# A change to a kernel

A Trainium2 kernel in Tile. Each change is traced through the code before it is run; then its result is given, and at the end why.

## The inputs

From the reference program:

~~~python
D_MODEL = 1024
BATCH = 1
SEQ = 256
DEPTH = 2
CHUNK = 64
Q_BLOCK = 128
N_GROUPS = 4
GROUP_WIDTH = D_MODEL // N_GROUPS
D_MIX = N_GROUPS * GROUP_WIDTH
HEAD_DIM = 64
N_HEADS_G = GROUP_WIDTH // HEAD_DIM
DIFF_D = HEAD_DIM // 2
Q_LORA = 256
KV_LORA = 128
QK_NOPE = 64
QK_ROPE = 32
V_HEAD = HEAD_DIM
ROPE_THETA = 10000.0
IDX_HEADS = 8
IDX_DIM = 32
TOPK_MAX = 256
BAND_CHUNKS = 8
REL_CLIP = 128
D_FF = 2816
N_EXPERTS = 8
TOP_K = 2
D_FF_EXPERT = 3584
N_DENSE = (DEPTH + 1) // 2
N_MOE = DEPTH // 2
EPS = 1e-6
IN_LAYOUT = (
    ('a_q', N_HEADS_G * 2 * DIFF_D), ('a_k', N_HEADS_G * 2 * DIFF_D), ('a_v', N_HEADS_G * 2 * DIFF_D),
    ('b_qd', Q_LORA), ('b_kvd', KV_LORA), ('b_kr', QK_ROPE),
    ('c_q', GROUP_WIDTH), ('c_k', GROUP_WIDTH), ('c_v', GROUP_WIDTH),
    ('c_qi', IDX_HEADS * IDX_DIM), ('c_ki', IDX_DIM), ('c_wi', IDX_HEADS),
    ('d_q', GROUP_WIDTH), ('d_k', GROUP_WIDTH), ('d_v', GROUP_WIDTH),
)
DEPTH_2 = 1
N_HEADS_NA = 8
GRID_W = 64
def setup_inputs(seed=0):
    out = dict(first_inputs(seed))
    for name, value in second_inputs(seed + 1).items():
        if name != "x":
            out[name + "_2"] = value
    return out
def setup_inputs(seed=0):
    import zlib
    import numpy as np
    out = dict(_drawn_inputs(seed))
    spreads = {}
    factors = {'mla_q_norm_g': 8.0, 'band_rel_bias': 2.978, 'ffn2_post_g_2': 3.524}
    for name, (base, spread) in spreads.items():
        noise = np.random.default_rng([zlib.crc32(name.encode()), seed]).standard_normal(out[name].shape)
        drawn = base * np.exp(spread * noise) if base else spread * noise
        out[name] = jnp.asarray(drawn.astype(out[name].dtype))
    for name, factor in factors.items():
        out[name] = (out[name] * factor).astype(out[name].dtype)
    return out
~~~

## The kernel

This version passes the check below. Parts that the changes do not touch are left out, as marked.

~~~python
import math
from contextlib import ExitStack
import concourse.bass as bass
import concourse.tile as tile
from concourse import mybir
from concourse._compat import with_exitstack
F32 = mybir.dt.float32
F32R = mybir.dt.float32r
BF16 = mybir.dt.bfloat16
I32 = mybir.dt.int32
AF = mybir.ActivationFunctionType
ALU = mybir.AluOpType
AX = mybir.AxisListType
D = 1024
T = 128
# ... lines 16 to 20 left out
NE = 8
# ... lines 22 to 38 left out
MOE_EXTRA = 3
# ... lines 40 to 62 left out
OFFS = {}
for _k, _p in PLANS.items():
# ... lines 65 to 68 left out
    OFFS[_k] = (_l, _o)
# ... lines 70 to 79 left out
def kernel_body(ctx: ExitStack, tc: tile.TileContext, a: dict, out: bass.AP):
    nc = tc.nc
    PS = bass.MemoryType.PSUM
    sml = ctx.enter_context(tc.tile_pool(name="sml", bufs=1))
    per = ctx.enter_context(tc.tile_pool(name="per", bufs=1))
    stp = ctx.enter_context(tc.tile_pool(name="stp", bufs=STAGES))
    spl = ctx.enter_context(tc.tile_pool(name="spl", bufs=PAIRS))
    wk = ctx.enter_context(tc.tile_pool(name="wk", bufs=2))
    psum = ctx.enter_context(tc.tile_pool(name="psum", bufs=4, space=PS))
    dram = ctx.enter_context(tc.tile_pool(name="dram", bufs=2, space=bass.MemoryType.DRAM))
    def hps(name="hps"):
        return psum.tile([T, 512], F32, tag="h", name=name, bufs=2)
    def pps(name="pps"):
        return psum.tile([T, 512], F32, tag="pj", name=name, bufs=2)
    def aps(name="aps"):
        return psum.tile([T, 512], F32, tag="acc", name=name)
# ... lines 96 to 117 left out
    def wload(key, flat, i, base=0, pool=None, tag="st"):
        k0, nk, c0, c1 = PLANS[key][i]
        w = c1 - c0
        o = base + OFFS[key][0][i]
        if pool is None:
            pool = stp
            if extra["pool"] is not None:
                if extra["n"] % (STAGES + extra["bufs"]) >= STAGES:
                    pool, tag = extra["pool"], "sx"
                extra["n"] += 1
        st = pool.tile([T, 2048], F32, tag=tag, name=tag, bufs=extra["bufs"] if tag == "sx" else None)
        nc.sync.dma_start(st[:, :nk * w], flat[o:o + T * nk * w].rearrange("(p f) -> p f", p=T))
        return st, nk, w
    def stages(pool, bufs=0):
# ... lines 132 to 135 left out
    def pair(pool=None, pre=""):
        into, tags, bufs = pool or spl, (pre + "hi", pre + "lo"), None
# ... lines 138 to 142 left out
    def wsplit(ld, pool=None, pre="", late=False, after=None, into=None, at=0):
        st, nk, w = ld
        hi, lo = into or pair(pool, pre)
        rest = []
        step = max(n for n in (1, 2, 4) if n * w <= (1024 if hold["n"] < FINE else wide["step"]))
        for k in range(0, nk, step):
            s = slice(k * w, min(k + step, nk) * w)
            d = slice(at + s.start, at + s.stop)
            c = nc.scalar.copy(hi[:, d], st[:, s])
            rest.append((lo[:, d], st[:, s], hi[:, d].bitcast(F32)))
            if late:
                continue
            d = nc.vector.tensor_tensor(*rest.pop(), op=ALU.subtract)
            for first, last, ops in hold["ops"]:
                if first <= hold["n"] < last:
                    behind(c, ops[0])
                    behind(d, ops[1])
            hold["n"] += min(step, nk) * w
            if after is not None:
                behind(c, after[0])
                behind(d, after[1])
        res = [(hi[:, s:s + w], lo[:, s:s + w]) for s in range(at, at + nk * w, w)]
        if not late:
            return res
        def finish():
            for r in rest:
                nc.vector.tensor_tensor(*r, op=ALU.subtract)
            return res
        return finish
# ... lines 172 to 279 left out
    def row_rstd(t, k, after=None):
# ... lines 281 to 286 left out
    def ada_steps(l, sec, on_pe=(), pool=None):
        base = l * OFFS["ada"][1]
# ... lines 289 to 292 left out
        p = [aps(f"adp{h}") for h in range(2)] if on_pe else None
        first = True
        for kg in range(4):
            st, _, _ = wload("ada", a["ada"], 4 * sec + kg, base=base)
# ... lines 297 to 346 left out
        row = wk.tile([T, D], F32, tag="row", name="row", bufs=2)
        later(nc.scalar.dma_start(row, a["rows"][r:r + 1, :].to_broadcast([T, D])))
        return row
    def project(hT, key, flat, bi, base=0, lead=False):
        p = [pps(f"pj{t}") for t in range(2)]
        if lead:
            lds = [wload(key, flat, 2 * bi + kg, base=base) for kg in range(2)]
            ws = [wsplit(ld) for ld in lds]
# ... lines 355 to 359 left out
        for kg in range(2):
            ld = wload(key, flat, 2 * bi + kg, base=base)
            w = ld[2]
            ws = wsplit(ld)
# ... lines 364 to 368 left out
    def out_proj(oT, flat, base, post):
        acc = [[pps(f"o0{n}") for n in range(2)], None]
        ws = {}
        def step(kg, t):
            if kg not in ws:
                ws[kg] = [wsplit(wload("w_out", flat, kg * 2 + n, base=base)) for n in range(2)]
            if acc[t] is None:
                acc[t] = [aps(f"o{t}{n}") for n in range(2)]
# ... lines 377 to 390 left out
    def normed_residual(row, scale=1.0, each=None):
# ... lines 392 to 402 left out
    def dense_ffn(hT, w1, w3, w2, post, hook=None, r=None, start=None):
        with ExitStack() as es:
            fp = es.enter_context(tc.tile_pool(name="ffp", bufs=2, reuse_waits="tile"))
            widen(es.enter_context(tc.tile_pool(name="ffq", bufs=1, reuse_waits="tile")), FFN_PAIRS)
            es.callback(widen)
            stages(es.enter_context(tc.tile_pool(name="ffx", bufs=FFN_EXTRA, reuse_waits="tile")), FFN_EXTRA)
            es.callback(stages, None)
            if start is None:
                acc = [[aps(f"fo{t}{n}") for n in range(2)] for t in range(2)]
# ... lines 412 to 422 left out
            for b in range(nb + 1):
                gT = [None, None]
                if b < nb:
                    w = FF_BLOCKS[b][1] - FF_BLOCKS[b][0]
                    hs, g = [], []
                    def gate(t, p):
# ... lines 429 to 443 left out
                    if b == 0 and start is not None:
                        lds = {(wi, kg): wload("f1", flat, kg) for kg in range(2) for wi, flat in enumerate((w1, w3))}
                        p = {(t, wi): aps(f"ff{wi}{t}") for t in range(2) for wi in range(2)}
                        for kg in range(2):
                            start(kg)
                            hl = pair()
                            ws = [wsplit(lds[wi, kg], into=hl, at=wi * 4 * w) for wi in range(2)]
# ... lines 451 to 454 left out
                        for t in range(2):
                            gate(t, p[t, 0])
                            value(t, p[t, 1])
                        acc = [[aps(f"fo{t}{n}") for n in range(2)] for t in range(2)]
                    elif b == 0:
                        ws = {}
                        for t in range(2):
                            for wi, flat in enumerate((w1, w3)):
# ... lines 463 to 465 left out
                                for kg in range(2):
                                    if t == 0:
                                        ws[wi, kg] = wsplit(wload("f1", flat, kg), into=hl, at=kg * 4 * w)
                                    up(p, t, kg, ws[wi, kg])
                                (value if wi else gate)(t, p)
                    else:
                        for wi, flat in enumerate((w1, w3)):
                            p = [pps(f"ff{wi}{t}") for t in range(2)]
                            for kg in range(2):
                                ws = wsplit(wload("f1", flat, 2 * b + kg))
# ... lines 476 to 481 left out
                            for t in range(2):
                                (value if wi else gate)(t, p[t])
                else:
                    gT = [transposes(b - 1, prev, t) for t in range(2)]
                if prev is not None:
                    last = b == nb
                    ws = []
                    if last:
                        ws = [wsplit(wload("f2", w2, 2 * (b - 1) + n)) for n in range(2)]
# ... lines 491 to 493 left out
                    for t, n in order:
                        if n == len(ws):
                            ws.append(wsplit(wload("f2", w2, 2 * (b - 1) + n)))
# ... lines 497 to 505 left out
    def softmax(t, nk, hs, logits, bias, lg):
        nh = len(hs)
        nm = small([T, nh], name="nm", bufs=3)
        sm = small([T, nh], name="sme", bufs=3)
        rc = small([T, nh], name="rc", bufs=3)
        for i, h in enumerate(hs):
            nc.vector.tensor_tensor_reduce(lg[:, i, :nk], logits(h), bias(h), op0=ALU.add, op1=ALU.min,
                                           scale=-1.0, scalar=3e38, accum_out=nm[:, i:i + 1])
            nc.scalar.activation(lg[:, i, :nk], lg[:, i, :nk], AF.Exp, bias=nm[:, i:i + 1], scale=-1.0,
# ... lines 515 to 567 left out
    def mix1(l, hT, hook, post):
        base = l * OFFS["w_in"][1]
        with tc.tile_pool(name="ap", bufs=1, reuse_waits="tile") as ap:
# ... lines 571 to 583 left out
            def nat(bi, w, tag="nat", pad=512):
                p = project(hT, "w_in", a["w_in"], bi, base=base, lead=bi == 4 and l > 0)
# ... lines 586 to 622 left out
            def pair_logits(t, qT, kb):
                nk = NK[t]
                cache = {}
                def f(h):
                    hp, i = divmod(h, 2)
                    if hp not in cache:
                        p = aps("lgp")
# ... lines 630 to 640 left out
            def finish(t, ch, lg, rc, v):
                nk = NK[t]
                po = aps("po")[:, :256].rearrange("p (h e) -> p h e", h=4)
# ... lines 644 to 659 left out
            def head_unit(t, ch, logits, bias, v, pre=None):
                nk = NK[t]
                st = {}
                def S():
                    lg = lgt()
                    if pre is not None:
                        pre(lg)
# ... lines 667 to 692 left out
            def a_unit(t, c):
# ... lines 694 to 696 left out
                def S():
                    cache = {}
                    def alog(i):
                        k = i // per_b
                        if k not in cache:
                            p = aps("alg")
# ... lines 703 to 710 left out
                def P():
                    lg, rc = st["lg"], st["rc"]
                    if c == 0:
                        poa[t] = aps("poa")[:, :256].rearrange("p (h e) -> p h e", h=4), small([T, 4], name=f"ra{t}")
# ... lines 715 to 756 left out
            for t in range(2):
# ... lines 758 to 762 left out
                for c in range(2):
                    nh = 512 // nk
                    for g0 in range(0, 4, nh):
                        p = aps("isc")
# ... lines 767 to 783 left out
            ust = stp.tile([T, 2048], F32, tag="st", name="ust")
# ... lines 785 to 838 left out
            def b_logits(t):
                def make():
                    nk = NK[t]
                    cache = {}
                    def blog(h):
                        hp, i = divmod(h, 2)
                        if hp not in cache:
                            cache[hp] = aps("blg")
# ... lines 847 to 857 left out
            def c_unit(t):
                nk = NK[t]
                def pre(lg):
                    for h in range(4):
                        nc.vector.tensor_tensor(lg[:, h, :nk], alibi(t, h), sels[t][:, :nk], op=ALU.add)
                return head_unit(t, 4, lambda: pair_logits(t, qTc, kbc), lambda lg: (lambda h: lg[:, h, :nk]),
                                 lambda h, kc: c2[kc][:, h * 64:(h + 1) * 64], pre)
# ... lines 865 to 869 left out
            dbias = stp.tile([T, 2048], F32, tag="st", name="dbias")
# ... lines 871 to 874 left out
            step = out_proj(oT, a["w_out"], l * OFFS["w_out"][1], post)
# ... lines 876 to 889 left out
    def moe_pick(mp, rnd, e, t, posm, yh, yl, ps=None, oh=None, match=True):
        ps = ps or [hps("gat") for _ in range(2)]
        o = mp.tile([T, T], F32R, tag=f"oh{t}", name="oh")
        pcol = posm[t][:, e:e + 1]
        if rnd:
# ... lines 895 to 899 left out
        if match:
            for n in range(2):
                moe_match(t, n, yh, yl, ps, oh)
        return ps, oh
    def moe_match(t, n, yh, yl, ps, oh):
        for i, src in enumerate((yh[t], yl[t])):
            nc.tensor.matmul(ps[n], oh[t], src[:, n * 512:(n + 1) * 512], start=t + i == 0, stop=t + i == 2)
    def moe_turn(mp, rnd, ps, oh, tp=None, xg=None, keep=False):
        xg = xg or mp.tile([T, D], F32, tag="xg", name="xg", bufs=1)
        tag, bufs = ("y", 2) if rnd else ("hT", 4)
# ... lines 910 to 912 left out
        def step(i):
# ... lines 914 to 927 left out
            rt["end"] = last
# ... lines 929 to 938 left out
    def moe_gather(mp, rnd, e, posm, yh, yl, tp=None):
        ps, oh = moe_pick(mp, rnd, e, 0, posm, yh, yl)
        ps, oh = moe_pick(mp, rnd, e, 1, posm, yh, yl, ps, oh)
        step = moe_turn(mp, rnd, ps, oh, tp)
# ... lines 943 to 945 left out
    def moe_slots(pool, posm, yd):
        sel, gate = rt["sel"], rt["gate"]
        zero = small([T, 9], I32, name="zslot", bufs=1)
        nc.vector.memset(zero, 0)
        tab = dram.tile([T * 9, 1], I32, name="slots")
# ... lines 951 to 954 left out
        for t in range(2):
            ok = small([T, 8], name="pok")
            nc.vector.scalar_tensor_tensor(ok, posm[t], 128.0, sel[t], op0=ALU.is_le, op1=ALU.mult)
            v = small([T, 8], name="pv")
            nc.vector.scalar_tensor_tensor(v, posm[t], 8.0, erow, op0=ALU.mult, op1=ALU.add)
# ... lines 960 to 975 left out
            nc.vector.scalar_tensor_tensor(v, posm[t], 7.0, erow7, op0=ALU.mult, op1=ALU.add)
            nc.vector.tensor_tensor(v, v, ok, op=ALU.mult)
            nc.vector.tensor_tensor(ok, ok, gate[t], op=ALU.mult)
# ... lines 979 to 988 left out
        lst = sml.tile([T, NE], I32, name="plist")
        nc.gpsimd.dma_start(lst, tab[0:T * NE, :].rearrange("(p f) o -> p (f o)", p=T))
# ... lines 991 to 994 left out
        return xg
    def moe_combine(t, pick, od, grow, pool):
        get, w = pick
        if t == 0:
            g = [wk.tile([T, D], F32, tag="y", name="ycomb", bufs=2) for _ in range(2)]
        else:
            g = [pool.tile([T, D], F32, tag=f"yc{i}", name="ycomb", bufs=1) for i in range(2)]
        for i in range(2):
            nc.gpsimd.indirect_dma_start(g[i], None, od[:, :],
                                         bass.IndirectOffsetOnAxis(ap=get[:, i:i + 1], axis=0))
        def add():
            f = nc.vector.tensor_scalar(g[0], g[0], w[:, 0:1], None, op0=ALU.mult)
            nc.vector.scalar_tensor_tensor(g[0], g[1], w[:, 1:2], g[0], op0=ALU.mult, op1=ALU.add)
            nc.vector.tensor_tensor(g[0], g[0], grow, op=ALU.mult)
            nc.vector.tensor_tensor(x[t], x[t], g[0], op=ALU.add)
            return f
        return add
    def moe_pass(mp, gp, rnd, gate, posm, yh, yl, grow, ld_fn, split_fn, first=None, yd=None):
        nb = len(FFE_BLOCKS)
        def gather(e):
            return moe_gather(gp, rnd, e, posm, yh, yl, mp if rnd else None)
        def scatter(e, acc, ohT):
            for n in range(2):
                sl = slice(n * 512, n * 512 + 512)
                eh = mp.tile([T, 512], F32R, tag="gh", name="eyh")
                el = mp.tile([T, 512], F32R, tag="gl", name="eyl")
                split_to(eh, el, acc[n])
                for t in range(2):
                    p = hps("sct")
                    nc.tensor.matmul(p, ohT[:, t * T:(t + 1) * T], eh, start=True, stop=False)
                    nc.tensor.matmul(p, ohT[:, t * T:(t + 1) * T], el, start=False, stop=True)
                    nc.vector.scalar_tensor_tensor(p, p, gate[t][:, e:e + 1], grow[:, sl],
                                                   op0=ALU.mult, op1=ALU.mult)
                    nc.vector.tensor_tensor(x[t][:, sl], p, x[t][:, sl], op=ALU.add)
        od = None if rnd else dram.tile([T * (NE - 1), D], F32, name="eod")
        def keep(e, acc):
            ey = wk.tile([T, D], F32, tag="y", name="ey", bufs=2)
            for n in range(2):
                nc.scalar.copy(halves(ey)[n], acc[n])
            nc.scalar.dma_start(od.rearrange("(p f) d -> p f d", p=T)[:, e, :], ey)
        def transposes(g):
            p = hps("egt")
            for j in range(4):
                nc.tensor.transpose(p[:, j * T:(j + 1) * T], g[:, j * T:(j + 1) * T], ident)
            gh = mp.tile([T, 512], F32R, tag="gh", name="egh")
            gl = mp.tile([T, 512], F32R, tag="gl", name="egl")
            split_to(gh, gl, p)
            return gh, gl
        def down(acc, e, b, g):
            for n in range(2):
                ld = ld_fn("e2", "e2", 2 * b + n, e)
                ws = split_fn(ld)
                for k in range(4):
                    mm3(acc[n], g[0][:, k * T:(k + 1) * T], g[1][:, k * T:(k + 1) * T], *ws[k],
                        b == 0 and k == 0, b == nb - 1 and k == 3)
        def finish_last(acc, ohT, gT, g):
            def products(n, b, g):
                ws = split_fn(ld_fn("e2", "e2", 2 * b + n, NE - 1))
                for k in range(4):
                    mm3(acc[n], g[0][:, k * T:(k + 1) * T], g[1][:, k * T:(k + 1) * T], *ws[k],
                        False, b == nb - 1 and k == 3)
            def back(n):
                sl = slice(n * 512, n * 512 + 512)
                e = wk.tile([T, D], F32R, tag="y", name="eys", bufs=2)
                split_to(halves(e)[0], halves(e)[1], acc[n])
                for t in range(2):
                    p = (pps if n else hps)("sct")
                    for i in range(2):
                        nc.tensor.matmul(p, ohT[:, t * T:(t + 1) * T], halves(e)[i], start=i == 0, stop=i == 1)
                    nc.vector.scalar_tensor_tensor(p, p, gate[t][:, NE - 1:NE], grow[:, sl], op0=ALU.mult, op1=ALU.mult)
                    nc.vector.tensor_tensor(x[t][:, sl], p, x[t][:, sl], op=ALU.add)
            products(0, nb - 2, gT)
            g = transposes(g)
            products(0, nb - 1, g)
            products(1, nb - 2, gT)
            back(0)
            products(1, nb - 1, g)
            return lambda: back(1)
        nxt = first or gather(0)
        prev = None
        done = None
        for e in range(NE):
            xh, xl, ohT = nxt
            acc = [aps(f"eo{n}") for n in range(2)]
            for b in range(nb):
                gT = None
                if rnd:
                    sg = mp.tile([T, D], F32, tag="sg", name="sg")
                    s, g = halves(sg)
                else:
                    s = mp.tile([T, 512], F32, tag="s", name="es")
                    g = mp.tile([T, 512], F32, tag="g", name="eg")
                for wi, nm in enumerate(("e1", "e3")):
                    p = pps(f"eh{wi}")
                    for kg in range(2):
                        ws = split_fn(ld_fn("e1", nm, 2 * b + kg, e))
                        for k in range(4):
                            kk = kg * 4 + k
                            m = mm3(p, xh[:, kk, :], xl[:, kk, :], *ws[k], kk == 0, kk == 7)
                            rt.setdefault("mm", m)
                        if wi == 0 and kg == 0 and prev is not None:
                            gT = transposes(prev[0])
                    if wi == 0:
                        nc.scalar.activation(s, p, AF.Silu)
                    else:
                        nc.vector.tensor_tensor(g, s, p, op=ALU.mult)
                if rnd == 0 and e == NE - 1 and b == nb - 1:
                    return finish_last(acc, ohT, gT, g)
                if prev is not None:
                    down(prev[1], prev[2], prev[3], gT)
                if done is not None and b == 1:
                    if rnd:
                        scatter(*done)
                    else:
                        keep(done[0], done[1])
                    done = None
                if b == 0 and e > 0:
                    done = (e - 1, prev[1], prev[4])
                prev = (g, acc, e, b, ohT)
                if rnd:
# ... lines 1115 to 1120 stand in the diff
                    xg = moe_fetch(gp, lst, e + 1, yd)
                if b == nb - 3 and e + 1 < NE:
                    oh = None
                    if e + 1 == NE - 1:
                        for t in range(2):
                            oh = moe_pick(gp, rnd, e + 1, t, posm, yh, yl, (None,), oh, False)[1]
                    turn = moe_turn(gp, rnd, None, oh, None, xg, True)
                    for i in range(6):
                        nxt = turn(i)
                if e == NE - 1 and b == 2:
                    add = [moe_combine(t, picks[t], od, grow, gp) for t in range(2)]
                if e == NE - 1 and b >= 4:
                    behind(add.pop(0)(), m)
        down(prev[1], prev[2], prev[3], transposes(prev[0]))
        scatter(prev[2], prev[1], prev[4])
    rt = {"r": [], "sel": [], "gate": [], "hn": [], "rows": []}
    def router_setup():
        gain, shift = mods[1, 4], mods[1, 3]
        router = sml.tile([T, 8, NE], F32, name="router")
        later(nc.scalar.dma_start(router, a["router"].rearrange("(c p) n -> p c n", p=T)))
        rgain = sml.tile([T, 8, NE], F32, name="rgain")
        nc.vector.tensor_tensor(rgain, router, gain.unsqueeze(2).to_broadcast([T, 8, NE]), op=ALU.mult)
        p = hps("rb")
        for c in range(8):
            nc.tensor.matmul(p[:, :NE], shift[:, c:c + 1].to_broadcast([T, T]), router[:, c, :],
                             start=c == 0, stop=c == 7)
        rt["bias"] = sml.tile([T, NE], F32, name="rbias")
        nc.scalar.copy(rt["bias"], p[:, :NE])
        rt["gain"] = rgain
        rt["dram"] = []
        for v in (gain, shift):
            m = dram.tile([8, T], F32, name="mrow")
            nc.scalar.dma_start(m.rearrange("c p -> p c"), v)
            rt["dram"].append(m)
    def router_rows():
        for v in rt["dram"]:
            row = wk.tile([T, D], F32, tag="y", name="wide", bufs=2)
            nc.scalar.dma_start(row, v.rearrange("c p -> (c p)").unsqueeze(0).to_broadcast([T, D]))
            rt["rows"].append(row)
    def router(t, acc):
        keep = wk.tile([T, 8, T], F32, tag="hT", name="keep", bufs=4)
        hn = wk.tile([T, D], F32, tag="hT", name="hn", bufs=4)
        sq = sum_tile(f"x{t}")
        st = {}
        ps = {}
        def residual(h):
            xs = halves(x[t])[h]
            nc.vector.tensor_tensor(acc[h], acc[h], halves(mods[1, 2])[h], op=ALU.mult)
            nc.vector.tensor_tensor(xs, acc[h], xs, op=ALU.add)
        def turn(h):
            ps[h] = hps("trr")
            for j in range(4):
                nc.tensor.transpose(ps[h][:, j * T:(j + 1) * T], halves(x[t])[h][:, j * T:(j + 1) * T], ident)
            jk = wk.tile([T, 512], BF16, tag="junk", name="junk", bufs=2)
            nc.scalar.activation(jk, halves(x[t])[h], AF.Square, accum_out=sq[:, h:h + 1])
            st["junk"] = jk
            nc.scalar.copy(keep[:, 4 * h:4 * h + 4, :], ps[h].rearrange("p (a b) -> p a b", a=4))
        def product(h):
            if h == 0:
                ps["rl"] = pps("rl")
            for c in range(4 * h, 4 * h + 4):
                nc.tensor.matmul(ps["rl"][:NE, :T], rt["gain"][:, c, :], keep[:, c, :], start=c == 0, stop=c == 7)
        def norm():
            st["r"] = rstd(sq, 2, D)
        def logits():
            lt = wk.tile([NE, T], F32, tag="junk", name="lt", bufs=2, padded_shape=[NE, 256])
            nc.scalar.copy(lt, ps["rl"][:NE, :T])
            p = pps("rlt")
            nc.tensor.transpose(p[:, :NE], lt, ident[:NE, :NE])
            st["lr"] = sml.tile([T, NE], F32, name=f"rlog{t}")
            nc.vector.scalar_tensor_tensor(st["lr"], p[:, :NE], st["r"], rt["bias"], op0=ALU.mult, op1=ALU.add)
        def select():
            m8b = small([T, 8], name="rm8b")
            nc.vector.memset(m8b, 3.0e38)
            m8 = small([T, 8], name="rm8")
            nc.vector.max(m8, st["lr"])
            nc.vector.tensor_copy(m8b[:, 0:2], m8[:, 0:2])
            wkk = small([T, 8], name="rwk")
            nc.vector.match_replace(wkk, m8b, st["lr"], -3.4e38)
            s = sml.tile([T, NE], F32, name=f"sel{t}")
            nc.vector.tensor_scalar(s, wkk, -3.3e38, None, op0=ALU.is_lt)
            st["m8"] = m8
            rt["sel"].append(s)
        def scaled(n):
            nc.vector.scalar_tensor_tensor(halves(hn)[n], halves(x[t])[n], st["r"], halves(rt["rows"][0])[n],
                                           op0=ALU.mult, op1=ALU.mult)
        def shifted(n):
            nc.vector.tensor_tensor(halves(hn)[n], halves(hn)[n], halves(rt["rows"][1])[n], op=ALU.add)
        def gates(step):
            if step == 0:
                nm = small([T, 1], name="rnm")
                nc.vector.tensor_scalar(nm, st["m8"][:, 0:1], -1.0, None, op0=ALU.mult)
                st["ex"] = small([T, 8], name="rex")
                nc.scalar.activation(st["ex"], st["lr"], AF.Exp, bias=nm)
                st["e2"] = small([T, 1], name="re2")
                nc.scalar.activation(st["e2"], st["m8"][:, 1:2], AF.Exp, bias=nm)
# ... lines 1217 to 1220 left out
            g = sml.tile([T, NE], F32, name=f"gate{t}")
            nc.vector.scalar_tensor_tensor(g, ex, e2, rt["sel"][t], op0=ALU.mult, op1=ALU.mult)
            rt["gate"].append(g)
        rt["hn"].append(hn)
# ... lines 1225 to 1227 left out
        for h in range(2):
            residual(h)
            turn(h)
        for h in range(2):
            product(h)
        norm()
        logits()
        for n in range(2):
            scaled(n)
            shifted(n)
        select()
        gates(0)
        gates(1)
    def moe():
        sel, gate = rt["sel"], rt["gate"]
        with tc.tile_pool(name="mo", bufs=1, reuse_waits="tile") as mo, \
                tc.tile_pool(name="mx", bufs=MOE_EXTRA, reuse_waits="tile") as mxp:
            posm = []
            yh = [mo.tile([T, D], F32R, name=f"yh{t}") for t in range(2)]
            yl = [mo.tile([T, D], F32R, name=f"yl{t}") for t in range(2)]
            early = {}
            stages(mxp, MOE_EXTRA)
            order = [(nm, 2 * b + i) for b, nm in ((0, "e1"), (0, "e3"), (1, "e1"), (1, "e3"), (0, "e2"), (2, "e1"), (2, "e3"))
                     for i in range(2)]
            for nm, i in order[:STAGES + MOE_EXTRA]:
                early[nm, i] = wload("e1" if nm == "e3" else nm, a[nm], i)
            idle = aps("idle")
            residual, turn, product, norm, logits, select, scaled, shifted, gates, st = router(1, rt["acc"])
            def warm(n):
                for _ in range(n):
                    nc.tensor.matmul(idle, st["junk"][:, 0:T], st["junk"], start=True, stop=True)
            def place(t):
                p = pps("cum")
                if t == 1:
                    nc.tensor.matmul(p[:, :8], ones, sel[0], start=True, stop=False)
                nc.tensor.matmul(p[:, :8], tri, sel[t], start=t == 0, stop=True)
                pm = sml.tile([T, 8], F32, name=f"posm{t}")
                nc.vector.tensor_tensor(pm, p[:, :8], sel[t], op=ALU.mult)
                posm.append(pm)
            def parts(t, n):
                split_to(halves(yh[t])[n], halves(yl[t])[n], halves(rt["hn"][t])[n])
            yd = dram.tile([2 * T, D], F32, name="yrows")
            def store(t):
                nc.gpsimd.dma_start(yd[t * T:(t + 1) * T, :], rt["hn"][t])
            with tc.manual_schedule():
                split = wsplit(early["e1", 0], late=True)
                for h in range(2):
                    residual(h)
                    turn(h)
                    warm(2)
                    product(h)
                split = [split()]
                for n in range(2):
                    nc.scalar.copy(halves(yh[0])[n], halves(rt["hn"][0])[n])
                norm()
                logits()
                place(0)
                gp, oh = moe_pick(mo, 0, 0, 0, posm, yh, yl, match=False)
                warm(6)
                select()
                gates(0)
                scaled(0)
                place(1)
                p = pps("cnt")
                nc.tensor.matmul(p[:, :8], ones, sel[0], start=True, stop=False)
                nc.tensor.matmul(p[:, :8], ones, sel[1], start=False, stop=True)
                oh = moe_pick(mo, 0, 0, 1, posm, yh, yl, gp, oh, False)[1]
                shifted(0)
                store(0)
                for n in range(2):
                    nc.vector.tensor_tensor(halves(yl[0])[n], halves(rt["hn"][0])[n], halves(yh[0])[n].bitcast(F32),
                                            op=ALU.subtract)
                    moe_match(0, n, yh, yl, gp, oh)
                warm(2)
                scaled(1)
                parts(1, 0)
                moe_match(1, 0, yh, yl, gp, oh)
                mx = sml.tile([T, 1], F32, name="mx")
                nc.vector.tensor_reduce(mx, p[:, :8], axis=AX.X, op=ALU.max)
                shifted(1)
# ... lines 1308 to 1313 stand in the diff
                trn(1)
                moe_match(1, 1, yh, yl, gp, oh)
                trn(2)
                gates(1)
                trn(3)
                trn(4)
                first = trn(5)
# ... lines 1321 to 1332 stand in the diff
                if e == 0 and k in split:
                    return split.pop(k)
                if e == 0 and k in early:
                    return early.pop(k)
                return wload(key, a[nm], i, base=e * OFFS[key][1])
            with tc.tile_pool(name="mp", bufs=2, reuse_waits="tile") as mp:
                widen(mp, MOE_PAIRS)
                rest = moe_pass(mp, mo, 0, gate, posm, yh, yl, grow, load,
                         lambda ld: ld if isinstance(ld, list) else wsplit(ld, after=end.pop() and (rt["mm"], rt["mm"]) if end else None),
# ... lines 1342 to 1347 stand in the diff
            stages(ap, MIX_EXTRA[1])
            widen(ap, MIX_PAIRS[1], 1024)
            lc = ap.tile([T, 512], F32, name="lc")
            nc.scalar.dma_start(lc, a["cst_lc"])
            oT = [(ap.tile([T, 8, T], F32R, name=f"o2h{t}"), ap.tile([T, 8, T], F32R, name=f"o2l{t}"))
                  for t in range(2)]
            pend = [None]
            def unit(S, P):
                S()
                if pend[0] is not None:
                    pend[0]()
                pend[0] = P
            po = {}
            vs = []
            def project_nat(bi, dst=None):
                p = project(hT, "qkv", a["qkv"], bi, lead=bi == 0)
                res = []
                for t in range(2):
                    n = ap.tile([T, 512], F32, tag="v2" if dst else "nat", name=f"n2{bi}{t}", bufs=4)
                    nc.scalar.activation(n, p[t], AF.Copy, scale=r[t])
                    res.append(n)
                return res
            def make_unit(g4, t, qT, kb, b3, v):
                grp, hf = divmod(g4, 2)
                st = {}
                def S():
                    lgf = row_logits(aps, t, 256, qT, kb)
                    lg = ap.tile([T, 4, 256], F32, tag="lg", name="lg2", bufs=3)
                    st["lg"] = lg
                    st["rc"], _ = softmax(t, 256, range(4), lgf, lambda i: b3[:, t, i, :], lg)
                def P():
                    lg, rc = st["lg"], st["rc"]
                    pt = ap.tile([T, 4, 2, T], F32, tag="pT", name="pT2", bufs=2)
                    transpose_p(ap, pt, lg, list(range(4)), 256)
                    p = aps("po2")[:, :256].rearrange("p (h e) -> p h e", h=4)
                    pv(p, pt, range(4), lambda i, kc: v[kc][:, (hf * 4 + i) * 64:(hf * 4 + i + 1) * 64], 256)
                    if hf == 0:
                        po[t] = ap.tile([T, 512], F32, tag="po", name="po", bufs=3), sum_tile(f"o{t}")
                    o, ss = po[t]
                    oh = o[:, hf * 256:(hf + 1) * 256]
                    nc.vector.tensor_tensor(oh.rearrange("p (h e) -> p h e", h=4), p, per_head(rc, 64), op=ALU.mult)
                    j = wk.tile([T, 256], BF16, tag="junk", name="junk", bufs=2, padded_shape=[T, 512])
                    nc.scalar.activation(j, oh, AF.Square, accum_out=ss[:, hf:hf + 1])
                    if hf == 0:
                        return
                    r = rstd(ss, 2, 512)
                    nc.vector.scalar_tensor_tensor(o, o, r, halves(og)[grp], op0=ALU.mult, op1=ALU.mult)
                    put_oT(oT, t, grp * 4, o)
                return S, P
            og = ap.tile([T, D], F32, name="og")
            nc.scalar.dma_start(og, a["rows"][ROW_OG:ROW_OG + 1, :].to_broadcast([T, D]))
            row = load_row(ROW_PM)
            res = normed_residual(row)
            def post(t, acc):
                res(t, acc)
                then(t)
            step = out_proj(oT, a["w_out2"], 0, post)
            v = None
            bi = 0
            units = []
            for g4 in range(4):
                qk = project_nat(bi)
                bi += 1
                if g4 % 2 == 0:
                    v = project_nat(bi, True)
                    bi += 1
                st = stp.tile([T, 2048], F32, tag="st", name="bst")
                nc.sync.dma_start(st, a["bias2"][g4])
                b3 = st.rearrange("p (t h k) -> p t h k", t=2, h=4)
                if g4 >= 2:
                    for t in range(2):
                        nc.vector.tensor_tensor(b3[:, t], b3[:, t],
                                                lc[:, t * 256:(t + 1) * 256].unsqueeze(1).to_broadcast([T, 4, 256]),
                                                op=ALU.add)
                qT = ap.tile([T, 2, 256], F32, tag="q2", name="q2", bufs=2)
                kb = ap.tile([T, 2, 256], F32, tag="k2", name="k2", bufs=2)
                for t in range(2):
                    pp = hps("q2t")
                    for c in range(4):
                        nc.tensor.transpose(pp[:, c * T:(c + 1) * T], qk[t][:, c * T:(c + 1) * T], ident)
# ... lines 1428 to 1441 left out
    with tc.tile_pool(name="up", bufs=1, reuse_waits="tile") as up:
# ... lines 1443 to 1506 left out
    mix1(1, h_m1[0], feed([(1, 3), router_setup, (1, 5)], MIX1_ADA), lambda t, acc: rt.update(acc=acc) if t else route0(acc))
# ... lines 1508 to 1599 left out
def _pack(w, key):
    import numpy as np
    parts = []
    for k0, nk, c0, c1 in PLANS[key]:
        parts.append(w[k0 * 128:(k0 + nk) * 128, c0:c1].reshape(nk, 128, c1 - c0).transpose(1, 0, 2).reshape(-1))
    return np.concatenate(parts)
def _layout(inp):
# ... lines 1607 to 1631 left out
    st = np.clip(qc - 8, 0, 48)
# ... lines 1633 to 1649 left out
    for n, w, k in (("e1", "moe_w1", "e1"), ("e3", "moe_w3", "e1"), ("e2", "moe_w2", "e2")):
        r[n] = np.concatenate([_pack(i[w][0, e], k) for e in range(NE)])
# ... lines 1652 to 1657 left out
def kernel(**inputs):
# ... lines 1659 to 1662 left out
    arrays, aps = {}, {}
    for name, v in _layout(inputs).items():
        arrays[f"in_{name}_dram"] = v
        aps[name] = nc.dram_tensor(f"in_{name}_dram", v.shape, mybir.dt.from_np(v.dtype), kind="ExternalInput").ap()
    out = nc.dram_tensor("out_0_dram", (256, D), F32, kind="ExternalOutput").ap()
    with tile.TileContext(nc) as tc:
        kernel_body(tc, aps, out)
    r = _run(nc, [arrays], core_ids=[0])
    return r.results[0]["out_0_dram"].reshape(1, 256, D)
~~~

## The check

Each version is built for the chip and then run in the instruction-level simulator with its race detector on. The run must end, and the outputs must be finite and agree with the reference within bounds. A version can fail by a data race, a semaphore race, a deadlock, NaN or inf, wrong values, a read of memory that it has not written, or a refusal by the build. The simulator fills memory that was never written with NaN and refuses most reads of bytes that still belong to an earlier tile. Tile gives a tile its slot at its first write; tiles of one tag take their slots in the order in which the code first writes them, while other ready work may be reordered; a deadlock over slots is found when the kernel is built.

## Change 1, to the kernel above

~~~diff
--- before.py
+++ after.py
@@ -1115,6 +1115,8 @@
                     if b == nb - 1 and e + 1 < NE:
                         nxt = gather(e + 1)
                     continue
+                if e == NE - 2 and b == 0:
+                    rt["most"] = nc.values_load(rt["mxi"][0:1, 0:1], min_val=0, max_val=256)
                 if e == 0 and b == 0:
                     lst, picks = moe_slots(gp, posm, yd)
                 if b == 1 and e + 1 < NE:
@@ -1308,6 +1310,7 @@
                 store(1)
                 mxi = sml.tile([T, 1], I32, name="mxi")
                 nc.vector.tensor_copy(mxi, mx)
+                rt["mxi"] = mxi
                 trn = moe_turn(mo, 0, gp, oh)
                 trn(0)
                 parts(1, 1)
@@ -1321,12 +1324,6 @@
                 end = [rt["end"]] * 2
             split = {("e1", i): v for i, v in enumerate(split)}
             grow = mods[1, 5]
-            most = nc.values_load(mxi[0:1, 0:1], min_val=0, max_val=256)
-            with tc.If(most > T):
-                with tc.tile_pool(name="mq", bufs=1) as mq:
-                    moe_pass(mq, mo, 1, gate, posm, yh, yl, grow,
-                             lambda key, nm, i, e: wload(key, a[nm], i, base=e * OFFS[key][1], pool=mq, tag="ovs"),
-                             lambda ld: wsplit(ld, pool=mq, pre="ov"))
             rt.pop("mm", None)
             def load(key, nm, i, e):
                 k = (nm, i)
@@ -1342,6 +1339,11 @@
                          first, yd)
                 stages(None)
                 widen()
+            with tc.If(rt["most"] > T):
+                with tc.tile_pool(name="mq", bufs=1) as mq:
+                    moe_pass(mq, mo, 1, gate, posm, yh, yl, grow,
+                             lambda key, nm, i, e: wload(key, a[nm], i, base=e * OFFS[key][1], pool=mq, tag="ovs"),
+                             lambda ld: wsplit(ld, pool=mq, pre="ov"))
         return rest
     def mix2(hT, r, then):
         with tc.tile_pool(name="bp", bufs=1, reuse_waits="tile") as ap:
~~~

### Trace

1. The diff, in order.
 - Hunk 1: in the round-0 loop at `e == NE - 2 and b == 0`, `rt["most"] = nc.values_load(rt["mxi"][0:1, 0:1], ...)`. It touches one int32 in `sml`.
 - Hunk 2: stores `rt["mxi"] = mxi` just after `tensor_copy(mxi, mx)`.
 - Hunk 3: removes the load and the whole `tc.If(most > T)` block before the main pass.
 - Hunk 4: puts that block after the main pass, after `stages(None)` and `widen()`, before `return rest`. It touches pool `mq`, `x`, `yh`, `yl`, `posm`, `gate`, and the PSUM tags "acc", "h" and "pj".

2. Who writes the loaded value, and under which name? `mxi` is written by `tensor_copy`, `rt["mxi"]` is set on the next line, and the main pass comes later. At e = 6, b = 0 the round-0 path reaches the new line, since the `if rnd:` branch ends in `continue`. `rt["most"]` therefore exists before `tc.If`. The overflow pass takes the `continue` branch and never repeats the load. This closes.

3. Does moving `rt.pop("mm", None)` ahead of everything matter? The main pass sets "mm" itself through `setdefault`. The overflow pass's `split_fn` is `wsplit(ld, pool=mq, pre="ov")` with no `after`, so a leftover "mm" is unread there.

4. Is `mq` larger in sum than before? The old block stood beside `mo` and `mx`. The new one stands beside the same two, outside the `with` of "mp". No new tile is added.

5. Are the sums into `x` changed? Overflow contributions are added after `back(0)` instead of before, and `back(1)` adds later. These are additions to the same tracked tiles, and only rounding order changes.

6. What is still live when the If starts? The main pass ends in `return lambda: back(1)`, and `moe` returns it as `rest`. `back(1)` holds `split_to(halves(e)[0], halves(e)[1], acc[1])`, traced only when the caller invokes `rest`, after the If. Thus `acc[1]` of expert 7, written by `products(1, nb - 1, g)`, keeps its slot through the If, unless `back(1)` can be scheduled ahead of it. That slot is one of the four of `aps`: `psum.tile(..., tag="acc")` in a pool with `bufs=4`. Before the change the overflow pass ran with no such tile pending.

7. How many "acc" slots does the overflow pass need?
 - e = 0, b = 1: `down` writes eo0 and eo1 of expert 0, two slots. With the held one, three of four are taken.
 - e = 1, b = 0: `down` finishes expert 0, then `done = (0, acc0, ohT)`.
 - e = 1, b = 1: `gT = transposes(prev[0])`, then `down(prev[1], ...)` first writes expert 1's eo0 (n = 0), the fourth slot, then eo1 (n = 1), which needs a fifth. Only afterwards does the code reach `scatter(*done)`, which reads expert 0's accumulators.

8. Can the scheduler pull the scatter ahead to free a slot? It is independent of expert 1's sums, so the accumulators alone do not forbid it. The scatter's first act is `split_to(eh, el, acc[n])`, with `eh` of tag "gh" and `el` of tag "gl" from `mp`. In this pass `mp` is `mq`, with `bufs=1`. The single "gh" and "gl" slots hold `egh` and `egl` from `transposes`, which `down` reads for n = 0 and again for n = 1. They are released only when the n = 1 matmuls have run.

9. The cycle: the n = 1 matmuls need an "acc" slot. One is held for `back(1)`, which lies after the If, and instructions outside an If cannot be interleaved into it. Expert 1's eo0 is held until its own later scatter. Expert 0's two are held until `scatter`. The scatter needs "gh" and "gl", which wait on those same n = 1 matmuls. In the previous order the fourth slot was free for eo1, so 2 + 2 = 4 fitted exactly.

10. Could the body of the If be skipped at run time? Slots are allocated at build whatever the value of `most`, so a small maximum does not help. The lines of `moe_turn` that place `ohT` are left out; they cannot free an "acc" slot.

11. Weighing: the register load, the pool space and the sum order close. The slot cycle between "acc" and "gh" is met on every schedule, because the held accumulator and the single-slot tags are fixed by the code. The build is expected to find a deadlock over slots.

Verdict before the run: it deadlocks (chance of passing: 5 in 100).

### Result

The version deadlocked.

~~~text
DeadlockException: Deadlock detected!
Tile row_19717 (needed by I-19718, InstDMACopy from kernel.py::348) is waiting for a slot of tag 'row' (without tag= or offset=, a tile's tag is its name) of pool 'wk' (bufs=2); all of that tag's slots are held by row_19708, row_4105.
Tile eo0_12339 (needed by I-12293, BassTileConditionalBlock from kernel.py::1342) is waiting for a slot of tag 'acc' of pool 'psum' (bufs=4); only 1 of that tag's slots is held (by eo1_11344), but this control-flow block can't start until as many are free as its body uses.
Tile st_20452 (needed by I-20453, InstDMACopy from kernel.py::129) is waiting for a slot of tag 'st' (without tag= or offset=, a tile's tag is its name) of pool 'stp' (bufs=4); all of that tag's slots are held by st_20138, st_20158, st_20197, st_20242.
If the tiles on a line above must be live at the same time, raise bufs= for their tag or give some of them another tag.
  line 1670, in kernel: with tile.TileContext(nc) as tc:
~~~

## Trying a fix

Step 6 found it: `eo1_11344` holds one of four `acc` slots until the returned `back(1)`. The message shows the block at line 1342 refused at its start, before step 9's inner cycle. The repair here traces `back(1)` before `tc.If`, and leaves the caller nothing to repeat.

~~~diff
--- before.py
+++ after.py
@@ -1340,4 +1340,5 @@
                 stages(None)
                 widen()
+            rest()
             with tc.If(rt["most"] > T):
                 with tc.tile_pool(name="mq", bufs=1) as mq:
@@ -1345,5 +1346,5 @@
                              lambda key, nm, i, e: wload(key, a[nm], i, base=e * OFFS[key][1], pool=mq, tag="ovs"),
                              lambda ld: wsplit(ld, pool=mq, pre="ov"))
-        return rest
+        return lambda: None
     def mix2(hT, r, then):
         with tc.tile_pool(name="bp", bufs=1, reuse_waits="tile") as ap:
~~~

With `back(1)` traced first, `eo1` is released before the block, so its body again has all four `acc` slots. The `eys` tile and the `sct` banks also end there, and `back(1)` runs once. The `row` and `st` waits likely stood behind the stalled block. The left-out caller could depend on when the callable runs, and another held tag could still show. These risks are modest, since `back` returns nothing and the overflow pass keeps its earlier pools. Chance of passing: 82 in 100.

The patched version passed the check.

The run confirms that the version builds and passes with `back(1)` traced before the block; it was not run on a chip. It does not show whether the overflow branch was taken. The patch cures the fault and keeps the late overflow pass. It gives up the deferral of `back(1)` into the caller's work. That the caller accepts an empty callable was a guess at left-out lines, which the pass supports.

## Why change 1 failed

The message itself gives the rule that decides the case: the conditional block "can't start until as many are free as its body uses". Of tag `acc` the block needs every slot that its body uses to be free before it starts, and with three of the four free it could not start.

The slot is freed when `split_to` in `back(1)` has read `acc[1]`; the adds into `x` do not hold it. That `split_to` writes `eys`, a tile of tag "y". In an overflow pass `moe_turn` also takes tag "y" (`tag, bufs = ("y", 2) if rnd`), and tiles of one tag are first written in code order. This is the likely reason why `back(1)`, traced after the block, could not go ahead of it; the lines of `moe_turn` that make the tile are left out. In the kernel before the change, the `tc.If` preceded the main pass, so no accumulator of that pass was held when the block started.

On a chip. The build stops while the instructions are being ordered, so no program exists and nothing reaches a chip.

The trace in hindsight. Steps 6 and 7 decided it: the slot held for `back(1)` plus the body's four makes five against `bufs=4`, which recounts correctly. Step 10 rightly kept the run-time value of `most` out of it.

Step 9 is false in "The cycle: the n = 1 matmuls need an "acc" slot": the reported waiter is the conditional block, which cannot start, so the "gh" and "gl" link is not part of the reported wait. The body uses all four: `acc = [aps(f"eo{n}") for n in range(2)]` makes two new `acc` tiles for each of its eight experts, against `bufs=4`. Step 11 repeats the fault in "The slot cycle between "acc" and "gh" is met on every schedule": its verdict held, but the wait is for the block to start.

Steps 2, 3 and 5 stand on the code. Step 4's pool sum stands too: the patched version builds with the same pools.

To carry over. When a conditional block is moved past code that returns deferred work, count the slots of each tag that the deferred work still holds and add those that tiles first written in the block's body use, since the block needs those slots free before it starts.
